# A change to a kernel

A Trainium2 kernel in raw Bass for eight cores. Each change is traced through the code before it is run; then its result is given, and at the end why.

## The inputs

From the reference program:

~~~python
D_MODEL = 2048
BATCH = 1
SEQ = 8192
DEPTH = 2
MEM_LEN = 256
HEAD_DIM = 128
N_MIX_HEADS = D_MODEL // HEAD_DIM
MEM_HEADS = 4
MEM_W = MEM_HEADS * HEAD_DIM
ATTN_GROUPS = ((128, 1), (512, 4), (2048, 16))
ATTN_HEADS = N_MIX_HEADS - MEM_HEADS
HEADS_PER_GROUP = ATTN_HEADS // len(ATTN_GROUPS)
ATTN_W = ATTN_HEADS * HEAD_DIM
ATTN_OUT_W = HEADS_PER_GROUP * HEAD_DIM
BLK = 128
SGU_GROUPS = ATTN_HEADS
SGU_GROUP_DIM = HEAD_DIM
SGU_W = SGU_GROUPS * SGU_GROUP_DIM
SGU_CHUNK = 128
ROT_DIM = HEAD_DIM // 4
ROPE_THETA = 500000.0
FFN_HIDDEN = ((8 * D_MODEL // 3 + 255) // 256) * 256
NORM_EPS = 1e-6
LN_EPS = 1e-5
NEG_INF = -1e30
kernel_name = 'hybrid_dilated_attn_gmlp_memory_trunk'
def setup_inputs(seed: int = 0) -> dict:
    key = jax.random.key(seed)
    ks = jax.random.split(key, 24)
    n_a = (DEPTH + 1) // 2
    n_b = DEPTH // 2
    def dense(k, shape, fan_in):
        return jax.random.normal(k, shape, jnp.float32) * (fan_in ** -0.5)
    def gain(k, shape):
        return 1.0 + 0.02 * jax.random.normal(k, shape, jnp.float32)
    def small(k, shape):
        return 0.02 * jax.random.normal(k, shape, jnp.float32)
    x = jax.random.normal(ks[0], (BATCH, SEQ, D_MODEL), jnp.float32)
    mem = jax.random.normal(ks[1], (BATCH, MEM_LEN, D_MODEL), jnp.float32)
    offset = jax.random.randint(ks[2], (BATCH, 1), 0, 4096, dtype=jnp.int32)
    positions = offset + jnp.arange(SEQ, dtype=jnp.int32)[None, :]
    return {
        'x': x,
        'mem': mem,
        'positions': positions,
        'mix_norm': gain(ks[3], (DEPTH, D_MODEL)),
        'mem_norm': gain(ks[4], (DEPTH, D_MODEL)),
        'w_mem_kv': dense(ks[5], (DEPTH, D_MODEL, 2 * MEM_W), D_MODEL),
        'ffn_norm': gain(ks[6], (DEPTH, D_MODEL)),
        'w_gate': dense(ks[7], (DEPTH, D_MODEL, FFN_HIDDEN), D_MODEL),
        'w_up': dense(ks[8], (DEPTH, D_MODEL, FFN_HIDDEN), D_MODEL),
        'w_down': dense(ks[9], (DEPTH, FFN_HIDDEN, D_MODEL), FFN_HIDDEN),
        'attn_w_in': dense(ks[10], (n_a, D_MODEL, 3 * ATTN_W + MEM_W), D_MODEL),
        'attn_w_out': dense(ks[11], (n_a, ATTN_OUT_W + MEM_W, D_MODEL), ATTN_OUT_W + MEM_W),
        'sgu_w_in': dense(ks[12], (n_b, D_MODEL, 2 * SGU_W + MEM_W), D_MODEL),
        'sgu_ln_g': gain(ks[13], (n_b, SGU_W)),
        'sgu_ln_b': small(ks[14], (n_b, SGU_W)),
        'sgu_w_spatial': dense(ks[15], (n_b, SGU_GROUPS, SGU_CHUNK, SGU_CHUNK), SGU_CHUNK),
        'sgu_b_spatial': gain(ks[16], (n_b, SGU_GROUPS, SGU_CHUNK)),
        'sgu_w_out': dense(ks[17], (n_b, SGU_W + MEM_W, D_MODEL), SGU_W + MEM_W),
        'final_norm': gain(ks[18], (D_MODEL,)),
    }
~~~

## The kernel

This version passes the check below. Parts that the changes do not touch are left out, as marked.

~~~python
import heapq
import numpy as np
import concourse.bass as bass
import concourse.mybir as mybir
from contextlib import ExitStack
from concourse.bass_utils import run_bass_kernel_spmd
F32 = mybir.dt.float32
BF16 = mybir.dt.bfloat16
F16 = mybir.dt.float16
I32 = mybir.dt.int32
AF = mybir.ActivationFunctionType
ALU = mybir.AluOpType
NCORES = 8
TOK = 1024
DM = 2048
FF = 5632
HALO = 2688
EPS = 1e-6
LN_EPS = 1e-5
KB = 1024
# ... lines 21 to 23 left out
class Op:
    __slots__ = ("eng", "ins", "wr", "dur", "deps", "raw", "prio", "slot", "cnt", "pos", "start",
                 "end", "cons", "after", "follow", "nd", "lat", "tbl", "waits", "sig", "clk", "ready")
class Prog:
# ... lines 28 to 34 left out
        self.prio = 0.0
# ... lines 36 to 45 left out
        o.eng, o.dur, o.slot, o.lat, o.tbl = eng, dur, slot, lat, tbl
# ... lines 47 to 49 left out
        o.prio = self.prio if prio is None else prio
# ... lines 51 to 80 left out
        o.after = list(after)
# ... lines 82 to 200 left out
    def build(self):
# ... lines 202 to 211 left out
        with ExitStack() as es:
# ... lines 213 to 216 left out
            def replay(e):
                def body(eng):
                    for o in self.order[e]:
                        for key, d in o.waits:
                            eng.wait_ge(sems[key], 16 * d.cnt if d.slot is not None else cnt[d])
# ... lines 222 to 238 left out
class Buf:
    def __init__(self, nc, name, off, nbytes, dt, parts=128, arena=None):
        self.off, self.nbytes = off, nbytes
# ... lines 242 to 252 left out
    def r(self, lo=0, hi=None):
        hi = self.n if hi is None else hi
        return ("S", self.off + lo * self.es, self.off + hi * self.es)
    def r3(self, nb, stride, lo, hi):
        return [("S", self.off + (b * stride + lo) * self.es, self.off + (b * stride + hi) * self.es) for b in range(nb)]
XB = [("g3", 0, 512), ("g3", 1, 512), ("g3", 2, 512), ("g3", 3, 512), ("g2", 0, 512), ("g1", 0, 128),
      ("own", 0, 512), ("own", 1, 512)]
XOFF = np.concatenate([[0], np.cumsum([16 * b[2] for b in XB])]).tolist()
W0_V = {2: (0, 1), 1: (4, 5), 0: (8, 9)}
W0_K = {2: (2, 3), 1: (6, 7), 0: (10, 11)}
# ... lines 263 to 268 stand in the diff
           (144, 189, 128, 152, 112, 18, 175), (120, 0, 145, 11, 183, 129, 190), (113, 152, 122, 169, 129, 145, 183)],
          [(185, 9, 120, 0, 136, 17, 129), (178, 154, 185, 143, 17, 119, 136), (9, 0, 40, 126, 150, 184, 176),
# ... lines 271 to 276 left out
def build():
    nc = bass.Bass("TRN2", target_bir_lowering=False)
    P = Prog(nc)
    def din(name, shape, dt=F32):
        return nc.dram_tensor(name, list(shape), dt, kind="ExternalInput").ap()
# ... lines 282 to 284 left out
    posr = din("posr", [128, 1024], I32)
    valid_d = din("valid", [128, 21])
    invf_d = din("invf", [128, 2])
    cmat_d = din("cmat", [128, 1600])
    gT_d = din("gT", [128, 96])
    gfin_d = din("gfin", [128, DM])
    w0 = din("w0", [26, 128, 4096])
    wo0 = din("wo0", [4, 128, 4096])
    wkv = din("wkv", [8, 128, 4096])
    w1 = din("w1", [14, 128, 4096])
    wo1 = din("wo1", [8, 128, 4096])
    wgu = din("wgu", [88, 128, 4096])
    wd = din("wd", [2, 128, NFF * DM])
    lngb_d = din("lngb", [128, 24])
    bsp_d = din("bsp", [128, 1536])
    wst_d = din("wst", [128, 1536])
# ... lines 301 to 306 stand in the diff
    arenas = [(nc.alloc_sbuf_tensor_at(f"units{i}", [128, n], F16, offset=BASE + lo), lo)
              for i, (lo, n) in enumerate(((0, 24 * KB), (112 * KB, 46 * KB + 384)))]
    def unit_arena(off):
        return arenas[off >= 112 * KB]
# ... lines 311 to 313 left out
    Vh = sb("Vh", 21 * KB, 4 * HALO * 2)
    QK = [sb("QK0", 42 * KB, 12 * KB), sb("QK1", 152 * KB, 12 * KB)]
    tabC = sb("tabC", 54 * KB, 4 * KB, F32)
    tabS = sb("tabS", 58 * KB, 4 * KB, F32)
    sqq = [sb(f"sq{i}", (42 + 4 * i) * KB, 4 * KB) for i in range(3)]
    stg = [sb(f"stg{i}", (152 + 16 * i) * KB, 16 * KB) for i in range(2)]
    tang = sb("tang", 128 * KB, 4 * KB, F32)
    tki = sb("tki", 132 * KB, 4 * KB, I32)
    tkf = sb("tkf", 136 * KB, 4 * KB, F32)
    tcm = sb("tcm", 140 * KB, 4 * KB, F32)
    Vo = sb("Vo", 128 * KB, 24 * KB)
# ... lines 325 to 327 left out
    Sq = [sb(f"Sq{i}", (128 + 8 * i) * KB, 8 * KB, F16) for i in range(3)]
    fring = [sb(f"fr{i}", o_ * KB, 8 * KB, F16) for i, o_ in enumerate((112, 184, 120, 192))]
    fT = [sb(f"ft{i}", o_ * KB, 8 * KB, F16) for i, o_ in enumerate((152, 160))]
    fst = [sb(f"fs{i}", 40 * KB + 2048 * i, 2048, F16) for i in range(4)]
    snap = [sb(f"snap{i}", 168 * KB + 2048 * i, 2048, F32) for i in range(6)]
    upb = [sb(f"upb{i}", 180 * KB + 1024 * i, 1024, F16) for i in range(4)]
# ... lines 334 to 340 stand in the diff
    tV = [sb(f"tV{i}", o_ * KB, 4 * KB, F16) for i, o_ in enumerate((200, 184, 188))]
    tU = sb("tU", 40 * KB, 8 * KB, F16)
# ... lines 343 to 350 stand in the diff
    rdm = sb("rdm", 190 * KB, 2048, F32)
    pm = [sb(f"pm{i}", 195 * KB + 1024 * i, 1024) for i in range(2)]
    xnA = [sb(f"xnA{i}", 192 * KB + 4096 * i, 4096, F16) for i in range(2)]
    xnB = [sb("xnB0", 44 * KB, 4096, F16), sb("xnB1", 40 * KB, 4096, F16)]
# ... lines 355 to 360 left out
    masks = sb("masks", 202 * KB, 2432)
    o = 212832 - 3200
    gT = sb("gT_s", o, 384, F32)
# ... lines 364 to 368 left out
    cm = sb("cmat_s", o, 512)
    o += 512
    idh = sb("idh", o, 256, F16)
# ... lines 372 to 374 left out
    def bank(b):
        return psall[:, b, :]
    def bankb(b):
        return psall[:, b, :].bitcast(F16)
    def PB(b):
        return ("P", b)
    ID_R, ON_R, OW_R, MK_R = idh.r(), cm.r(0, 128), cm.r(128, 256), masks.r()
    ident = idh.ap
    ones = cm[0:128]
# ... lines 384 to 388 left out
    eps_ap = small[102:103]
    STAT0 = 128
    def kreg(k):
        return ("K", k)
# ... lines 393 to 397 left out
    def pe(ins, rd, wr, n, cnt=None, **kw):
        c = len(ins) if cnt is None else cnt
        return P.op("pe", ins, rd, wr, c * mmt(n), **kw)
    def act(f, rd, wr, n, tbl=None, **kw):
        return P.op("act", f, rd, wr, actt(n), tbl=tbl, **kw)
    def dve(f, rd, wr, n, acc=1, **kw):
        return P.op("dve", f, rd, wr, dvet(n, acc), **kw)
    def spdma(f, rd, wr, slot, mb, **kw):
        return P.op("sp", f, rd, wr, mb / 0.33, slot=slot, **kw)
    def pooldma(f, rd, wr, slot, mb, **kw):
        return P.op("pool", f, rd, wr, mb / 0.33, slot=slot, **kw)
    class Ring:
        order = (96, 104, 112, 120)
# ... lines 411 to 417 stand in the diff
            key = (at, half)
            if key not in self.bufs:
# ... lines 420 to 427 stand in the diff
        i = bk_i.get(pool, 0)
        bk_i[pool] = i + 1
        return pool[i % len(pool)]
# ... lines 431 to 434 left out
    def interleave(a, b):
        na, nb = len(a), len(b)
        j = 0
        for i, f in enumerate(a):
            f()
            while j < nb and (j + 1) * na <= (i + 1) * nb:
                b[j]()
                j += 1
        while j < nb:
# ... lines 444 to 449 stand in the diff
    spdma(lambda q: q.dma_start(out=invf, in_=invf_d), [], [kreg("invf")], "c3", 0.1)
    spdma(lambda q: q.dma_start(out=lngb, in_=lngb_d), [], [kreg("lngb")], "c4", 0.1)
# ... lines 452 to 454 left out
    def rot_tables():
# ... lines 456 to 458 left out
        for which, dst in ((0, tabS), (1, tabC)):
            src = tang
            if which == 1:
                dve(lambda v: v.tensor_scalar(out=tcm.ap, in0=tang.ap, scalar1=float(np.pi / 2), scalar2=None, op0=ALU.add),
                    [tang.r()], [tcm.r()], 1024)
                src = tcm
# ... lines 465 to 480 left out
    def rotary(b, n, dst, dreg, q, c0, st=1):
# ... lines 482 to 488 left out
        dve(lambda v: v.tensor_tensor(out=tb, in0=bank(b)[0:32, 0:n], in1=tabC.ap[qs, c0:c0 + n], op=ALU.mult),
            [PB(b), tabC.r()], [t2[i].r()], n)
        dve(lambda v: v.tensor_tensor(out=ta, in0=ta, in1=tabS.ap[qs, c0:c0 + n], op=ALU.mult),
            [t1[i].r(), tabS.r()], [t1[i].r()], n)
        dve(lambda v: v.tensor_tensor(out=dst[0:32], in0=classes(ta, st), in1=classes(tb, st), op=ALU.add), [t1[i].r(), t2[i].r()], dreg, n)
    sq_i = [0]
# ... lines 495 to 500 stand in the diff
            st_i[0] += 1
            sg, step, base = stg[sid], n, 0
        else:
            sid, sg, step, base = 2 + own, hT, TOK, own * n
        ri = rs_i[0] % 2
        rs_i[0] += 1
        rb = rsb[ri]
        b = nextbank((6, 7))
        def quarter(qd):
# ... lines 510 to 547 stand in the diff
                dve(lambda v: v.tensor_copy(out=keep_rs.ap, in_=rb[0:n]), [rb.r(0, n)], [keep_rs.r()], n)
            return dmas
        def scale(k):
            def f():
                lo = k * step + base
                dst = sg[lo:lo + n]
                f_ = lambda v: v.scalar_tensor_tensor(out=dst, in0=dst, scalar=gT[g0 + k:g0 + k + 1], in1=rb[0:n], op0=ALU.mult, op1=ALU.mult)
                if own is None:
                    dve(f_, [sg.r(lo, lo + n), rb.r(0, n), gT.r()], [sg.r(lo, lo + n)], n)
                else:
                    dve(f_, [sg.r(lo, lo + n), rb.r(0, n), gT.r()], [sg.r(lo, lo + n)], n)
            return f
        return front, [scale(k) for k in range(16)], sg
    def x_src(bi):
        n = XB[bi][2]
        return lambda qd: xT[:, XOFF[bi] + qd * 4 * n: XOFF[bi] + (qd + 1) * 4 * n]
    TILE0 = {0: 0, 1: 4, 2: 8, 3: 12, 4: 16, 5: 20}
# ... lines 565 to 596 stand in the diff
                b = nextbank(P0B)
                c0 = (hd % 2) * 128
                for hf in range(2):
                    pe([(lambda t, k=k: t.matmul(bank(b)[:, 0:n], w[k * 256 + c0:k * 256 + c0 + 128], hb[k * n:(k + 1) * n],
                                                 start=(k == 0), stop=(k == 15))) for k in range(hf * 8, hf * 8 + 8)],
                       [w.r(), hb.r(hf * 8 * n, (hf + 1) * 8 * n)], [PB(b)], n)
                t0 = TILE0[bi] * 128
                lo = hd * HALO + t0
# ... lines 605 to 611 stand in the diff
        if gi == 2:
            return strided(row, 8, j, 0, 128)
        if gi == 1:
# ... lines 615 to 617 left out
    def own_v(gi):
        units = []
        def unit(j):
            def f():
                ws = [weights(("v", gi, h), w0[W0_V[gi][h]]) for h in range(2)]
                b = nextbank(P0B)
                for hf in range(2):
                    pe([(lambda t, k=k, hf=hf: t.matmul(
                        bank(b), own_tile(hT[k * TOK:(k + 1) * TOK], gi, j), ws[hf][(k % 8) * 512:(k % 8 + 1) * 512],
                        start=(hf == 0 and k == 0), stop=(hf == 1 and k == 15))) for k in range(hf * 8, hf * 8 + 8)],
                       [ws[hf].r(), hT.r(hf * 8 * TOK, (hf + 1) * 8 * TOK)], [PB(b)], 512)
                lo = (gi * 8 + j) * 512
                act(lambda a: a.copy(out=Vo[lo:lo + 512], in_=bank(b)), [PB(b)], [Vo.r(lo, lo + 512)], 512)
            return f
        return [unit(j) for j in range(8)]
    def mem_units(layer, mT, KT, VT):
        units = []
        def kunit(m):
            def f():
                w = weights(("mk", layer, m // 2), wkv[layer * 4 + m // 2])
                b = nextbank(P0B)
                c0 = (m % 2) * 128
                pe([(lambda t, k=k: t.matmul(bank(b)[:, 0:256], w[k * 256 + c0:k * 256 + c0 + 128], mT[k * 256:(k + 1) * 256],
                                             start=(k == 0), stop=(k == 15))) for k in range(16)],
                   [w.r(), mT.r(0, 4096)], [PB(b)], 256)
                act(lambda a: a.copy(out=KT[m * 256:(m + 1) * 256], in_=bank(b)[:, 0:256]), [PB(b)],
                    [KT.r(m * 256, (m + 1) * 256)], 256)
            return f
        def vunit(mt):
            def f():
                ws = [weights(("mv", layer, h), wkv[layer * 4 + 2 + h]) for h in range(2)]
                b = nextbank(P0B)
                for hf in range(2):
                    pe([(lambda t, k=k, hf=hf: t.matmul(bank(b), mT[(hf * 8 + k) * 256 + mt * 128:(hf * 8 + k) * 256 + mt * 128 + 128],
                                                 ws[hf][k * 512:(k + 1) * 512], start=(hf == 0 and k == 0), stop=(hf == 1 and k == 7)))
                        for k in range(8)], [ws[hf].r(), mT.r(0, 4096)], [PB(b)], 512)
                act(lambda a: a.copy(out=VT[mt * 512:(mt + 1) * 512], in_=bank(b)), [PB(b)],
                    [VT.r(mt * 512, (mt + 1) * 512)], 512)
            return f
        return [kunit(m) for m in range(4)] + [vunit(mt) for mt in range(2)]
    def qk_units(s):
        qk = QK[s % 2]
        units = []
        def unit(gi, c, th):
            def f():
                w = weights(("qk", s, gi), w0[W0_S + s * 3 + gi])
                b = nextbank(OB)
                proj(b, 512, [(lambda t, k=k: t.matmul(
                    bank(b), w[k * 256 + c * 128:k * 256 + c * 128 + 128], hT[k * TOK + th * 512:k * TOK + th * 512 + 512],
                    start=(k == 0), stop=(k == 15))) for k in range(16)], [w.r()] + hT.r3(16, TOK, th * 512, th * 512 + 512))
                lo = (gi * 2 + c) * TOK
                st = (1, 4, 8)[gi] if c else 16
                m = 512 // st
                dst = qk[lo:lo + TOK].rearrange("p (r m) -> p r m", r=st)[:, :, th * m:(th + 1) * m] if st > 1 else qk[lo + th * 512:lo + th * 512 + 512]
                rotary(b, 512, dst, qk.r3(st, 2 * m, lo + th * m, lo + (th + 1) * m), 1 + th, 512, st)
            return f
        for gi in range(3):
# ... lines 675 to 678 left out
    def qm_units():
        def unit(m, th):
            def f():
                w = weights(("qm", m // 2), w0[W0_QM[m // 2]])
                c = m % 2
                b = nextbank(OB)
                proj(b, 512, [(lambda t, k=k: t.matmul(
                    bank(b), w[k * 256 + c * 128:k * 256 + c * 128 + 128], hT[k * TOK + th * 512:k * TOK + th * 512 + 512],
                    start=(k == 0), stop=(k == 15))) for k in range(16)], [w.r()] + hT.r3(16, TOK, th * 512, th * 512 + 512))
                lo = m * TOK + th * 512
                act(lambda a: a.copy(out=qmT[lo:lo + 512], in_=bank(b)), [PB(b)], [qmT.r(lo, lo + 512)], 512)
            return f
        return [unit(m, th) for m in range(4) for th in range(2)]
    OB = (0, 1)
# ... lines 693 to 737 stand in the diff
    def mem1(k):
        sl = slice(k * 256, (k + 1) * 256)
# ... lines 740 to 756 stand in the diff
    pm_i = [0]
    ma_i = [0]
    def mem_attn(layer, m, q_ap, q_reg, dst, dst_regs):
        memKT, memV, pt = memKTs[layer], memVs[layer], pts[layer]
        if layer:
            scb, (accb, denb) = (4, 5), (6, 7)
            rv, rr = rdm.ap, rdm.r()
            shp = lambda a: a.rearrange("p (a t) -> p a t", t=128)
        else:
            scb, (accb, denb) = (2, 3), ((4, 5), (6, 7))[ma_i[0] % 2]
            ro = (ma_i[0] % 2) * 512
            rv, rr = rden0[ro:ro + 512], rden0.r(ro, ro + 512)
# ... lines 769 to 771 left out
        for mt in range(2):
            sb_ = nextbank(scb)
# ... lines 774 to 795 left out
    def attend(s):
        qk, pt, rden = QK[s % 2], pts[0], rden0
        Q = [qk[gi * 2 * TOK:gi * 2 * TOK + TOK] for gi in range(3)]
        K = [qk[(gi * 2 + 1) * TOK:(gi * 2 + 2) * TOK] for gi in range(3)]
        touched = set()
        state = {"prev": None}
# ... lines 802 to 811 stand in the diff
            pt_i[0] += 1
            q = pm[pm_i[0] % 2]
# ... lines 814 to 817 left out
            offs = []
            for (kv, q_ap, nq, pvs) in items:
                mm.append(lambda t, c=c, kv=kv, q_ap=q_ap, nq=nq: t.matmul(bank(sb_)[:, c:c + nq], kv[0], q_ap, start=True, stop=True))
                offs.append(c)
                rdk += kv[3]
                rdv += kv[4]
# ... lines 824 to 830 stand in the diff
            mi = m_ap.unsqueeze(1).to_broadcast([128, nrep, w_]) if nrep > 1 else m_ap.unsqueeze(1)
            dve(lambda v: v.tensor_tensor(out=po, in0=pi, in1=mi, op=ALU.mult), [p.r(0, tot), MK_R], [q.r(0, tot)], tot, 2)
            def pv():
                mm2 = []
                for (kv, q_ap, nq, pvs), off in zip(items, offs):
# ... lines 836 to 852 left out
        def g1_item(kt):
            kv = kv_h(20) if kt < 0 else kv_o(0, kt)
# ... lines 855 to 871 left out
        for rb in range(2):
# ... lines 873 to 882 left out
    def x_load(t, after=()):
# ... lines 884 to 921 left out
        (ms, ms_r), (bi, bi_r) = last, bias
# ... lines 923 to 934 left out
        for _ in range(3):
# ... lines 936 to 938 left out
        lo = ((tok // 512 * 2 + k // 8) * 8 + k % 8) * 512 + tok % 512
# ... lines 940 to 943 left out
    def quarter(th, hf):
        return hTq[(th * 2 + hf) * 4096:(th * 2 + hf + 1) * 4096].rearrange("p (k t) -> p k t", t=512)
    def norm_tile(xn, t, g0, early, lo, hi=2048):
# ... lines 947 to 1011 left out
    def ffn(layer, tiles_done, half_done):
        bufs = {}
        nl = [0]
# ... lines 1015 to 1017 left out
        def pump():
            prog = True
            while prog:
                prog = False
                held_ = []
                for e in list(todo_):
                    key, lo, hi, req, fn = e
# ... lines 1025 to 1031 left out
                    else:
                        held_.append((lo, hi))
        def want(key, buf, lo, hi, req, fn):
            r = buf.r(lo, hi)
            todo_.append((key, r[1], r[2], req, fn))
        def retire(*keys):
# ... lines 1038 to 1050 stand in the diff
                [w.r(0, 3072)], [T.r(0, 2048)], 2048, 2)
            dve(lambda v: v.tensor_tensor(out=T[2048:3072], in0=w[2048:3072], in1=T[0:1024], op=ALU.subtract),
# ... lines 1053 to 1059 left out
        def steps(p):
            w, T = bufs[p], fT[p % 2]
            X, Y, V = {0: (0, 1, 6), 1: (3, 4, 7), 2: (2, 5, 1)}.get(p, ((0, 1, 2), (3, 4, 5))[p % 2])
            sb_ = fst[p % 4]
# ... lines 1064 to 1072 left out
            def hidden(th, g_src, g_reg, u):
                sg = take(sgb, sg_i)
# ... lines 1075 to 1110 left out
        U = {(g, tp): (sb(f"u{layer}_{g}_{tp}", int(UPLACE[layer][g][tp][0] * KB), DGROUPS[g][1] * 512, F16, unit_arena(UPLACE[layer][g][tp][0] * KB)),
                       sb(f"v{layer}_{g}_{tp}", int(UPLACE[layer][g][tp][1] * KB), DGROUPS[g][1] * 384, F16, unit_arena(UPLACE[layer][g][tp][1] * KB))) for g in range(3) for tp in range(4)}
        steps_ = [(g, jp) for g in range(3) for jp in range(2)]
        BS = {(n, k): sb(f"b{layer}_{n}_{k}", o_ * KB, DGROUPS[steps_[n][0]][1] * 512, F16) for n in range(6) for k, o_ in zip(BKEYS, BPLACE[layer][n])}
# ... lines 1115 to 1125 left out
            def load():
                spdma(lambda q: q.dma_start(out=u.ap, in_=hid[tp][:, f0 * 256:(f0 + G) * 256]),
                      [kreg(f"hid{f0 + k}") for k in range(G)], [u.r()], f"u{tp}", G * 0.066)
# ... lines 1129 to 1145 left out
            def load(key):
                o_ = base + ("B11", "B21", "B12", "B22").index(key) * w_
                b_ = BS[n, key]
                want((n, key), b_, 0, w_, [], lambda: pooldma(lambda q: q.dma_start(out=b_.ap, in_=wd[layer][:, o_:o_ + w_]),
                                                              [U[0, 3][0].r()] if n == 1 else [], [b_.r()],
                                                              f"b{key}", G * 0.131))
# ... lines 1152 to 1168 left out
        def dsets(n, tps):
# ... lines 1170 to 1181 left out
            def prod(b, a_, u, key, first, last):
                f, rg, _ = a_
                w = BS[n, key]
                pe([(lambda t, k=k: t.matmul(bank(b), f(u, k), w[k * 512:(k + 1) * 512], start=(first and k == 0), stop=(last and k == hG - 1),
                                             skip_group_check=True)) for k in range(hG)], [w.r()] + rg(u), [PB(b)], 512)
            j1, j2 = 2 * jp, 2 * jp + 1
            for i, (b, a_, key, first, last, dt, j) in enumerate((
# ... lines 1189 to 1192 left out
                for tp in tps:
# ... lines 1194 to 1200 left out
                    if jp == 1 and i in (2, 4, 5, 6):
                        retire((("U2", "U1", "U", "U3")[(2, 4, 5, 6).index(i)], g, tp))
# ... lines 1203 to 1205 left out
                assert not any(a < r[2] and r[1] < e for a, e in live.values())
# ... lines 1207 to 1212 stand in the diff
                tsum(p + 1)
# ... lines 1214 to 1237 left out
            if p == NFF - 2:
                break
# ... lines 1240 to 1245 stand in the diff
                retire(("fs", p % 4))
        for i, f in enumerate(zip(steps(NFF - 2), steps(NFF - 1))):
# ... lines 1248 to 1298 left out
        for o_, x, y_ in (("T1", "B12", "B11"), ("T2", "B22", "T1"), ("B12", "B22", "B12"), ("T4", "B21", "T2")):
# ... lines 1300 to 1375 left out
    def v_units(cb):
        B = blocks_v(cb)
# ... lines 1378 to 1390 left out
    for cb in range(3):
# ... lines 1392 to 1400 left out
        if cb == 1:
# ... lines 1402 to 1409 stand in the diff
        for t in range(8):
            ag, bo = bn_agg[:, t * 2:t * 2 + 2], t * 18
            dve(lambda v, ag=ag, bo=bo: v.bn_aggr(out=ag, in_=bn_all[:, bo:bo + 18]), [rsm.r(bo, bo + 18)], [kreg("ag%d" % t)], 18)
# ... lines 1413 to 1420 left out
        for _ in range(3):
# ... lines 1422 to 1435 left out
    def tsum_u(w):
        T = tU
# ... lines 1438 to 1442 left out
    def piece_u(w, rows, gated):
        T = tU
# ... lines 1445 to 1464 left out
        def out(c, th, src, src_r, s_=None):
# ... lines 1466 to 1496 left out
        dst, dr = g_row(g, th)
# ... lines 1498 to 1540 left out
        for hf in range(2):
# ... lines 1542 to 1604 left out
    ones = np.ones((128, 128), bool)
    own = (k <= q)
# ... lines 1607 to 1610 left out
    m1 = [by(prev, 16, 8), by(both, 16, 16), by(own, 16, 8)]
    m2 = [by(prev, 4, 32), by(both, 4, 64), by(own, 4, 32)]
# ... lines 1613 to 1625 left out
    gT = np.concatenate([np.asarray(g, np.float32).reshape(16, 128).T for g in gl], axis=1)
    half = 16
# ... lines 1628 to 1633 left out
    for gi in (2, 1, 0):
# ... lines 1635 to 1639 left out
        for gi in range(3):
# ... lines 1641 to 1647 left out
        kv = np.asarray(inp["w_mem_kv"][l], np.float32)
        pw += [_piece(kv, 0, 16, rg(0, 256)), _piece(kv, 0, 16, rg(256, 256)), _piece(kv, 0, 8, rg(512, 512)), _piece(kv, 1024, 8, rg(512, 512))]
        g_, u_ = np.asarray(inp["w_gate"][l], np.float32), np.asarray(inp["w_up"][l], np.float32)
# ... lines 1651 to 1659 left out
        pd.append(np.concatenate(pl, axis=1))
# ... lines 1661 to 1667 left out
        p1.append(np.concatenate([_piece(w1, 0, 8, a), _piece(w1, 0, 8, b), _piece(w1, 1024, 8, b), _piece(w1, 1024, 8, a)], axis=1))
# ... lines 1669 to 1718 left out
~~~

## The check

Each version is built for the chip and then run in the instruction-level simulator with its race detector on. The run must end, and the outputs must be finite and agree with the reference within bounds. A version can fail by a data race, a semaphore race, a deadlock, NaN or inf, wrong values, a read of memory that it has not written, or a refusal by the build. The simulator fills memory that was never written with NaN and refuses most reads of bytes that still belong to an earlier tile. The race detector takes semaphore waits and drains, with what follows from them, as order. Queue order serves between TensorE's matmuls and transposes, except in the row-tile case below; on another engine it does not order a compute instruction's write after an earlier compute instruction's read, whatever the distance. It also counts as data races, when nothing orders them, two engines on one PSUM bank and 32-partition quadrant, reads included; two matmuls from different row tiles of one tiling mode into one bank and quadrant; and two Pool instructions in which different Q7 cores both read or both write the same 16 partitions, the cores being counted from each operand's start partition. A wait on an engine's compute instruction covers its earlier compute instructions. Most reads of SBUF or PSUM bytes last written under another tensor's name are refused, padding included.

## Change 1, to the kernel above

~~~diff
--- before.py
+++ after.py
@@ -263,6 +263,7 @@
 W0_QM = (12, 13)
 W0_S = 14
 NFF = FF // 128
+MEM1_AT = (5, 10, 15, 20)
 DGROUPS = [(0, 14), (14, 16), (30, 14)]
 BKEYS = ("B11", "B21", "B12", "B22", "T1", "T2", "T4")
 BPLACE = [[(185, 7, 121, 0, 136, 17, 128), (114, 178, 185, 168, 121, 18, 136), (128, 10, 112, 0, 175, 18, 120),
@@ -301,6 +302,7 @@
     y = nc.dram_tensor("y", [TOK, DM], F32, kind="ExternalOutput").ap()
     mk1d = nc.dram_tensor("mk1d", [128, 1024], F16).ap()
     mv1d = nc.dram_tensor("mv1d", [128, 1024], BF16).ap()
+    m1x = nc.dram_tensor("m1x", [128, 4096], F16).ap()
     hid = nc.dram_tensor("hid", [4, 128, NFF * 256], F16).ap()
     def sb(name, off, nbytes, dt=BF16, arena=None):
         return Buf(nc, name, off, nbytes, dt, arena=arena)
@@ -334,7 +336,11 @@
     sgb = [sb(f"sgb{i}", 200 * KB + 1024 * i, 1024, F16) for i in range(3)]
     gfin = sb("gfin", 134 * KB, 8 * KB, F32)
     G1 = sb("G1", 152 * KB, 32 * KB, F16)
-    memT1p = sb("memT1p", 160 * KB, 8 * KB)
+    memT1p = sb("memT1p", 160 * KB, 8 * KB, F16)
+    memT1 = sb("memT1", 32 * KB, 8 * KB, F16)
+    mst = [sb("mst", 203 * KB, 1024, F16), sb("msv", 203 * KB, 1024)]
+    rsh = sb("rsh", 197 * KB, 256, F32)
+    wsrc = sb("wsrc", 192 * KB, 1024)
     Btab = sb("Btab", 32 * KB, 6 * KB, F32)
     wsT = sb("wsT", 200 * KB, 3 * KB, F16)
     onesh = sb("onesh", 188 * KB, 256, F16)
@@ -343,8 +349,6 @@
     snv = sb("snv", 152 * KB, 32 * KB, F32)
     snapU = [sb(f"snu{i}", (192 + 2 * i) * KB, 2 * KB, F32) for i in range(4)]
     ut = [sb(f"ut{i}", o_ * KB, KB, F16) for i, o_ in enumerate((203, 38, 39))]
-    mkt = sb("mkt", 176 * KB, 2 * KB, F16)
-    mvt = sb("mvt", 178 * KB, 2 * KB)
     memKTs = [sb("memKT0", 180 * KB, 2048), sb("memKT1", 184 * KB, 2048, F16)]
     memVs = [sb("memV0", 182 * KB, 2048), sb("memV1", 186 * KB, 2048)]
     pts = [[sb(f"pt{l}_{i}", o_ * KB + 1024 * i, 1024) for i in range(3 - l)] for l, o_ in enumerate((192, 188))]
@@ -411,7 +415,7 @@
         n = 0
         bufs = {}
         gen = {}
-        def load(self, src, half=False, at=None):
+        def load(self, src, half=False, at=None, parts=1):
             if at is None:
                 at = self.order[self.n % 4]
                 self.n += 1
@@ -420,8 +424,12 @@
                 self.bufs[key] = sb(f"ring{at}_{int(half)}", at * KB, 8 * KB, F16 if half else BF16)
             self.gen[at] = self.gen.get(at, 0) + 1
             rb = self.bufs[key]
-            pooldma(lambda g: g.dma_start(out=rb.ap, in_=src), [], [rb.r()], f"w{at}", 2.1)
-            return rb
+            if parts == 1:
+                pooldma(lambda g: g.dma_start(out=rb.ap, in_=src), [], [rb.r()], f"w{at}", 2.1)
+                return rb
+            n = rb.n // parts
+            return rb, [(lambda i=i: pooldma(lambda g: g.dma_start(out=rb[i * n:(i + 1) * n], in_=src[:, i * n:(i + 1) * n]), [],
+                                             [rb.r(i * n, (i + 1) * n)], f"w{at}_{i}", 2.1 / parts)) for i in range(parts)]
     R = Ring()
     bk_i = {}
     def nextbank(pool):
@@ -444,6 +452,8 @@
             b[j]()
             j += 1
     dve(lambda v: v.memset(eps_ap, EPS), [], [kreg("eps")], 1)
+    dve(lambda v: v.memset(ones, 1.0), [], [ON_R], 128)
+    dve(lambda v: v.memset(wsrc.ap, 1.0), [], [wsrc.r()], 512)
     act(lambda a: a.activation(out=small[254:255], in_=eps_ap, func=AF.Ln), [kreg("eps")], [kreg("warm")], 1, tbl="exp")
     spdma(lambda q: q.dma_start(out=gT.ap, in_=gT_d), [], [gT.r()], "c1", 0.1)
     spdma(lambda q: q.dma_start(out=validb, in_=valid_d), [], [kreg("valid")], "c2", 0.1)
@@ -495,6 +505,21 @@
     rs_i = [0]
     st_i = [0]
     ACC = float(DM) ** -0.5
+    def square(src, reg, n, sq, shape):
+        so = shape(sq[0:4 * n])
+        act(lambda a: a.activation(out=so, in_=src, func=AF.Square, scale=ACC), reg, [sq.r(0, 4 * n)], 4 * n)
+    def add_sq(x, y_, lo, n):
+        dve(lambda v: v.tensor_tensor(out=x[0:n], in0=x[0:n], in1=y_[lo:lo + n], op=ALU.add),
+            [x.r(0, n), y_.r(lo, lo + n)], [x.r(0, n)], n, 2)
+    def squares(quarter, qreg, n, shape):
+        tot, tmp = sqq[sq_i[0] % 2], sqq[2]
+        sq_i[0] += 1
+        square(quarter(0), qreg(0), n, tot, shape)
+        for qd in range(1, 4):
+            square(quarter(qd), qreg(qd), n, tmp, shape)
+            add_sq(tot, tmp, 0, 4 * n)
+        add_sq(tot, tot, 2 * n, 2 * n)
+        return tot
     def norm_T(src_of, n, g0, keep_rs=None, own=None):
         if own is None:
             sid = st_i[0] % 2
@@ -510,38 +535,15 @@
             return sg.ap.rearrange("p (k t) -> p k t", t=step)[:, qd * 4:qd * 4 + 4, base:base + n] if own is not None else sg[qd * 4 * n:(qd + 1) * 4 * n]
         def qreg(qd):
             return [sg.r(k * step + base, k * step + base + n) for k in range(qd * 4, qd * 4 + 4)]
-        def front(after=(), pre=True):
+        def front(after=()):
             dmas = []
             for qd in range(4):
                 dst = quarter(qd)
-                if not pre and qd == 1:
-                    pooldma(lambda g: g.dma_start(out=cm.ap, in_=cmat_d[:, 128:384]), [], [cm.r()], "c0", 0.15)
-                    pooldma(lambda g: g.dma_start(out=masks.ap, in_=cmat_d[:, 384:1600]), [], [masks.r(), kreg("cm")], "c7", 0.35)
-                    pooldma(lambda g: g.dma_start(out=idh.ap, in_=cmat_d[:, 0:128]), [], [idh.r()], "c6", 0.1)
                 dmas.append(pooldma(lambda g, dst=dst, qd=qd: g.dma_start(out=dst, in_=src_of(qd)), [],
                                     qreg(qd), f"x{sid}_{qd}", 4 * n * 512 / 1e6, after=after))
-            for hf in range(2):
-                bufs = []
-                for qq in range(2):
-                    qd = hf * 2 + qq
-                    sq = sqq[sq_i[0] % 3]
-                    sq_i[0] += 1
-                    bufs.append(sq)
-                    so = sq[0:4 * n] if own is None else sq[0:4 * n].rearrange("p (k t) -> p k t", t=n)
-                    act(lambda a, so=so, qd=qd: a.activation(out=so, in_=quarter(qd), func=AF.Square, scale=ACC),
-                        qreg(qd), [sq.r(0, 4 * n)], 4 * n)
-                A_, B_ = bufs
-                if not pre:
-                    for i_, sq in enumerate(bufs):
-                        pe([(lambda t, j=j, sq=sq, hf=hf, i_=i_: t.matmul(bank(b)[:, 0:n], ones, sq[j * n:(j + 1) * n],
-                                                                          start=(hf == 0 and i_ == 0 and j == 0), stop=(hf == 1 and i_ == 1 and j == 3)))
-                            for j in range(4)], [sq.r(0, 4 * n), ON_R], [PB(b)], n)
-                    continue
-                dve(lambda v, A_=A_, B_=B_: v.tensor_tensor(out=A_[0:4 * n], in0=A_[0:4 * n], in1=B_[0:4 * n], op=ALU.add),
-                    [A_.r(0, 4 * n), B_.r(0, 4 * n)], [A_.r(0, 4 * n)], 4 * n, 2)
-                pe([(lambda t, j=j, A_=A_, hf=hf: t.matmul(bank(b)[:, 0:n], ones, A_[j * n:(j + 1) * n],
-                                                           start=(hf == 0 and j == 0), stop=(hf == 1 and j == 3)))
-                    for j in range(4)], [A_.r(0, 4 * n), ON_R], [PB(b)], n)
+            tot = squares(lambda qd: quarter(qd), qreg, n, (lambda so: so) if own is None else (lambda so: so.rearrange("p (k t) -> p k t", t=n)))
+            pe([(lambda t, j=j: t.matmul(bank(b)[:, 0:n], ones, tot[j * n:(j + 1) * n], start=(j == 0), stop=(j == 1))) for j in range(2)],
+               [tot.r(0, 2 * n), ON_R], [PB(b)], n)
             act(lambda a: a.activation(out=rb[0:n], in_=bank(b)[:, 0:n], func=AF.Ln, bias=eps_ap), [PB(b), kreg("eps")], [rb.r(0, n)], n, tbl="exp")
             act(lambda a: a.activation(out=rb[0:n], in_=rb[0:n], func=AF.Exp, scale=-0.5), [rb.r(0, n)], [rb.r(0, n)], n, tbl="exp")
             if keep_rs is not None:
@@ -565,32 +567,77 @@
     QUAD = {0: (0, 0), 1: (1, 0), 2: (2, 0), 3: (3, 0), 4: (0, 512), 5: (3, 512), 6: (1, 512), 7: (2, 512)}
     P0B = (0, 1, 2, 3, 4, 5)
     held = {}
+    PLAN = {("v", 2): (96, 104), ("k", 2): (112, 120), ("v", 1): (112, 120), ("k", 1): (96, 104), ("v", 0): (112, 120), ("k", 0): (96, 104),
+            ("qk", 0): (96, 104, 96), ("mk", 0): (112, 120), ("mv", 0): (112, 120), ("qm",): (104, 96),
+            ("qk", 1): (112, 120, 104), ("qk", 2): (96, 112, 120), ("qk", 3): (104, 96, 104)}
     def weights(key, src):
         if key not in held:
-            rb = R.load(src)
+            rb = R.load(src, at=PLAN[key[:-1]][key[-1]])
             held[key] = (rb, R.gen[rb.off // KB])
         rb, g = held[key]
         assert R.gen[rb.off // KB] == g, key
         return rb
+    def halo_in(bi):
+        n = XB[bi][2]
+        sid = st_i[0] % 2
+        st_i[0] += 1
+        sg = stg[sid]
+        src = x_src(bi)
+        b = nextbank((6, 7))
+        tot, tmp = sqq[sq_i[0] % 2], sqq[2]
+        sq_i[0] += 1
+        c0, nt = TILE0[bi], n // 128
+        rv, rk = rsh[c0:c0 + nt], rsh[32 + c0:32 + c0 + nt]
+        rv_r, rk_r = rsh.r(c0, c0 + nt), rsh.r(32 + c0, 32 + c0 + nt)
+        def load(qd):
+            lo, hi = qd * 4 * n, (qd + 1) * 4 * n
+            return pooldma(lambda g: g.dma_start(out=sg[lo:hi], in_=src(qd)), [], [sg.r(lo, hi)], f"x{sid}_{qd}", 4 * n * 512 / 1e6)
+        def prep(qd):
+            lo, hi = qd * 4 * n, (qd + 1) * 4 * n
+            square(sg[lo:hi], [sg.r(lo, hi)], n, tmp if qd else tot, lambda so: so)
+            for k in range(qd * 4, qd * 4 + 4):
+                dve(lambda v, k=k: v.tensor_scalar(out=sg[k * n:(k + 1) * n], in0=sg[k * n:(k + 1) * n], scalar1=gT[k:k + 1], scalar2=None, op0=ALU.mult),
+                    [sg.r(k * n, (k + 1) * n), gT.r()], [sg.r(k * n, (k + 1) * n)], n, 4)
+            if qd:
+                add_sq(tot, tmp, 0, 4 * n)
+        def factor():
+            add_sq(tot, tot, 2 * n, 2 * n)
+            pe([(lambda t, j=j, tt=tt: t.matmul(bank(b)[:, tt:tt + 1], tot[j * n + tt * 128:j * n + tt * 128 + 128], ones[:, 0:1],
+                                                start=(j == 0 and tt == 0), stop=(j == 1 and tt == nt - 1), skip_group_check=True))
+                for tt in range(nt) for j in range(2)], [tot.r(0, 2 * n), ON_R], [PB(b)], 128)
+            act(lambda a: a.activation(out=rv, in_=bank(b)[:, 0:nt], func=AF.Ln, bias=eps_ap), [PB(b), kreg("eps")], [rv_r], nt, tbl="exp")
+            act(lambda a: a.activation(out=rv, in_=rv, func=AF.Exp, scale=-0.5), [rv_r], [rv_r], nt, tbl="exp")
+            dve(lambda v: v.tensor_scalar(out=rk, in0=rv, scalar1=128 ** -0.5, scalar2=None, op0=ALU.mult), [rv_r], [rk_r], nt)
+        return sg, load, [lambda qd=qd: prep(qd) for qd in range(4)] + [factor]
     def halo_units(bi, hb):
         kind, _, n = XB[bi]
         gi = {"g3": 2, "g2": 1, "g1": 0}[kind]
-        units = []
+        def v_mm(b, tt, k0):
+            w = weights(("v", gi, k0 // 8), w0[W0_V[gi][k0 // 8]])
+            pe([(lambda t, k=k, w=w: t.matmul(bank(b), hb[k * n + tt * 128:k * n + tt * 128 + 128],
+                                         w[(k % 8) * 512:(k % 8 + 1) * 512], start=(k == 0), stop=(k == 15)))
+                for k in (k0, k0 + 1)],
+               [w.r(k0 % 8 * 512, k0 % 8 * 512 + 1024)] + [hb.r(k * n + tt * 128, k * n + tt * 128 + 128) for k in (k0, k0 + 1)], [PB(b)], 512)
+        def v_out(b, tt):
+            tile = TILE0[bi] + tt
+            dst = Vh.ap.rearrange("p (s t c) -> p s t c", s=4, c=128)[:, :, tile, :]
+            act(lambda a: a.activation(out=dst, in_=bank(b).rearrange("p (s c) -> p s c", c=128), func=AF.Copy, scale=rsh[tile:tile + 1]),
+                [PB(b), rsh.r(tile, tile + 1)], Vh.r3(4, HALO, tile * 128, tile * 128 + 128), 512)
         def vunit(tt):
             def f():
-                ws = [weights(("v", gi, h), w0[W0_V[gi][h]]) for h in range(2)]
                 b = nextbank(P0B)
                 for k0 in range(0, 16, 2):
-                    w = ws[k0 // 8]
-                    pe([(lambda t, k=k, w=w: t.matmul(bank(b), hb[k * n + tt * 128:k * n + tt * 128 + 128],
-                                                 w[(k % 8) * 512:(k % 8 + 1) * 512], start=(k == 0), stop=(k == 15)))
-                        for k in (k0, k0 + 1)],
-                       [w.r()] + [hb.r(k * n + tt * 128, k * n + tt * 128 + 128) for k in (k0, k0 + 1)], [PB(b)], 512)
-                tile = TILE0[bi] + tt
-                dst = Vh.ap.rearrange("p (s t c) -> p s t c", s=4, c=128)[:, :, tile, :]
-                act(lambda a: a.copy(out=dst, in_=bank(b).rearrange("p (s c) -> p s c", c=128)), [PB(b)],
-                    Vh.r3(4, HALO, tile * 128, tile * 128 + 128), 512)
+                    v_mm(b, tt, k0)
+                v_out(b, tt)
             return f
+        def v_quarters():
+            bs = [nextbank(P0B) for _ in range(n // 128)]
+            for qd in range(4):
+                for tt, b in enumerate(bs):
+                    for k0 in (qd * 4, qd * 4 + 2):
+                        v_mm(b, tt, k0)
+            for tt, b in enumerate(bs):
+                v_out(b, tt)
         def kunit(hd):
             def f():
                 w = weights(("k", gi, hd // 2), w0[W0_K[gi][hd // 2]])
@@ -605,7 +652,7 @@
                 q, cc = QUAD[bi]
                 rotary(b, n, KTh[lo:lo + n], [KTh.r(lo, lo + n)], q, cc)
             return f
-        return [vunit(t) for t in range(n // 128)], [kunit(h) for h in range(4)]
+        return [v_quarters] if bi == 0 else [vunit(t) for t in range(n // 128)], [kunit(h) for h in range(4)]
     def strided(row, st, r, m0, n):
         return row.rearrange("p (m r) -> p r m", r=st)[:, r, m0:m0 + n]
     def own_tile(row, gi, j):
@@ -693,45 +740,50 @@
     def xnorm(bi):
         kind, th, n = XB[bi]
         return norm_T(x_src(bi), n, 0, own=th if kind == "own" else None)
-    n0 = xnorm(0)
-    n0[0](pre=False)
-    weights(("v", 2, 0), w0[W0_V[2][0]])
-    weights(("v", 2, 1), w0[W0_V[2][1]])
-    spdma(lambda q: q.dma_start(out=tki.ap, in_=posr), [kreg("cm")], [tki.r()], "c5", 0.5)
+    H = [halo_in(bi) for bi in range(6)]
+    def run(fs):
+        for f in fs:
+            f()
+    parts = []
+    for h in range(2):
+        rb, ld = R.load(w0[W0_V[2][h]], at=PLAN["v", 2][h], parts=2)
+        held["v", 2, h] = (rb, R.gen[rb.off // KB])
+        parts += ld
+    for qd in range(4):
+        parts[qd]()
+        H[0][1](qd)
     for h in range(2):
         weights(("k", 2, h), w0[W0_K[2][h]])
-    for f in n0[1]:
-        f()
+    spdma(lambda q: q.dma_start(out=tki.ap, in_=posr), [H[0][0].r(0, 2048)], [tki.r()], "c5", 0.5)
+    WB = 7
+    warm = [P.op("pe", lambda t: t.matmul(bank(WB), ones, wsrc.ap, start=True, stop=True), [ON_R, wsrc.r()], [], 0.43, prio=1e9)
+            for _ in range(40)]
+    run(H[0][2])
     rot_tables()
-    WB = 5
-    warm = [P.op("pe", lambda t: t.matmul(bank(WB), ones, masks[0:512], start=True, stop=True), [ON_R, masks.r(0, 512)], [], 0.43, prio=1e9)
-            for _ in range(24)]
-    n1 = xnorm(1)
-    n1[0]()
-    v_, k_ = halo_units(0, n0[2])
-    interleave(v_ + k_, n1[1])
-    n2, no0 = xnorm(2), xnorm(6)
-    d2 = n2[0]()
+    def loads(bi):
+        return [H[bi][1](qd) for qd in range(4)]
+    loads(1)
+    v_, k_ = halo_units(0, H[0][0])
+    interleave(v_ + k_, H[1][2])
+    no0, no1 = xnorm(6), xnorm(7)
+    d2 = loads(2)
     no0[0](after=d2[3:])
-    v_, k_ = halo_units(1, n1[2])
-    interleave(v_ + k_, n2[1] + no0[1])
-    n3, no1 = xnorm(3), xnorm(7)
-    d3 = n3[0]()
+    v_, k_ = halo_units(1, H[1][0])
+    interleave(v_ + k_, H[2][2] + no0[1])
+    d3 = loads(3)
     no1[0](after=d3[3:])
-    v_, k_ = halo_units(2, n2[2])
-    interleave(v_ + k_, n3[1] + no1[1])
-    n4 = xnorm(4)
-    n4[0]()
-    v_, k_ = halo_units(3, n3[2])
-    interleave(v_ + own_v(2), n4[1])
-    for f in k_:
-        f()
-    n5 = xnorm(5)
-    n5[0]()
-    interleave(own_v(1), n5[1])
-    v_, k_ = halo_units(4, n4[2])
-    for f in v_ + k_:
-        f()
+    pooldma(lambda g: g.dma_start(out=masks.ap, in_=cmat_d[:, 384:1600]), [], [masks.r()], "c7", 0.62)
+    pooldma(lambda g: g.dma_start(out=cm[128:256], in_=cmat_d[:, 256:384]), [], [OW_R], "c0", 0.1)
+    pooldma(lambda g: g.dma_start(out=idh.ap, in_=cmat_d[:, 0:128]), [], [idh.r()], "c6", 0.1)
+    v_, k_ = halo_units(2, H[2][0])
+    interleave(v_ + k_, H[3][2] + no1[1])
+    loads(4)
+    v_, k_ = halo_units(3, H[3][0])
+    interleave(v_ + k_ + own_v(2), H[4][2])
+    loads(5)
+    interleave(own_v(1), H[5][2])
+    v_, k_ = halo_units(4, H[4][0])
+    run(v_ + k_)
     nm = norm_T(lambda qd: memT_d[:, qd * 1024:(qd + 1) * 1024], 256, 64, keep_rs=rsm)
     nm[0]()
     mraw = nm[2]
@@ -740,17 +792,15 @@
         dve(lambda v: v.scalar_tensor_tensor(out=memT1p[sl], in0=mraw[sl], scalar=gT[80 + k:81 + k], in1=rsm.ap, op0=ALU.mult, op1=ALU.mult),
             [mraw.r(sl.start, sl.stop), rsm.r(), gT.r()], [memT1p.r(sl.start, sl.stop)], 256)
         nm[1][k]()
-    interleave(own_v(0), [lambda k=k: mem1(k) for k in range(16)])
-    v_, k_ = halo_units(5, n5[2])
+    v_, k_ = halo_units(5, H[5][0])
+    ov = own_v(0)
     qk0 = qk_units(0)
     mu = mem_units(0, nm[2], memKTs[0], memVs[0])
-    mu1 = mem_units(1, memT1p, mkt, mvt)
-    for f in v_ + qk0[0:4] + k_ + qk0[4:8] + mu[0:4] + qk0[8:12] + mu[4:6] + mu1:
-        f()
-    spdma(lambda q: q.dma_start(out=mk1d, in_=mkt.ap), [mkt.r()], [kreg("mk1d")], "m1", 0.26)
-    spdma(lambda q: q.dma_start(out=mv1d, in_=mvt.ap), [mvt.r()], [kreg("mv1d")], "m2", 0.26)
-    for f in qm_units():
-        f()
+    qm = qm_units()
+    run(v_ + ov[0:4] + k_ + ov[4:8])
+    interleave(qk0[0:8], [lambda k=k: mem1(k) for k in range(16)])
+    spdma(lambda q: q.dma_start(out=m1x, in_=memT1p.ap), [memT1p.r()], [kreg("m1x")], "m1", 0.52)
+    run(mu[0:4] + qk0[8:12] + qm[0:4] + mu[4:6] + qm[4:8])
     pt_i = [0]
     su_i = [0]
     mem_last = [None]
@@ -802,10 +852,10 @@
         def kv_h(tile):
             lo, lv = s * HALO + tile * 128, (3 - s) * HALO + tile * 128
             return (KTh[lo:lo + 128], Vh[lv:lv + 128], vbf_h[:, tile:tile + 1].to_broadcast([128, 128]), [KTh.r(lo, lo + 128)],
-                    [Vh.r(lv, lv + 128), kreg("vbf")])
+                    [Vh.r(lv, lv + 128), kreg("vbf")], tile)
         def kv_o(gi, j):
             lo = (gi * 8 + j) * 512 + (3 - s) * 128
-            return (K[gi][:, j * 128:(j + 1) * 128], Vo[lo:lo + 128], ones, [], [Vo.r(lo, lo + 128), ON_R])
+            return (K[gi][:, j * 128:(j + 1) * 128], Vo[lo:lo + 128], ones, [], [Vo.r(lo, lo + 128), ON_R], None)
         def batch(gi, items, masks):
             sb_ = nextbank((2, 3))
             p = pt[pt_i[0] % 3]
@@ -824,7 +874,16 @@
                 c += nq
             tot = c
             pe(mm, rdk, [PB(sb_)], tot // len(mm))
-            act(lambda a: a.activation(out=p[0:tot], in_=bank(sb_)[:, 0:tot], func=AF.Exp, scale=128 ** -0.5), [PB(sb_)], [p.r(0, tot)], tot, tbl="exp")
+            runs = []
+            for (kv, q_ap, nq, pvs), off in zip(items, offs):
+                if kv[5] is None and runs and runs[-1][2] is None:
+                    runs[-1][1] = off + nq
+                else:
+                    runs.append([off, off + nq, kv[5]])
+            for lo, hi, tile in runs:
+                sc = 128 ** -0.5 if tile is None else rsh[32 + tile:33 + tile]
+                act(lambda a, lo=lo, hi=hi, sc=sc: a.activation(out=p[lo:hi], in_=bank(sb_)[:, lo:hi], func=AF.Exp, scale=sc),
+                    [PB(sb_)] + ([] if tile is None else [rsh.r(32 + tile, 33 + tile)]), [p.r(lo, hi)], hi - lo, tbl="exp")
             m_ap, nrep, w_ = masks
             pi = p[0:tot].rearrange("p (a b) -> p a b", b=w_)
             po = q[0:tot].rearrange("p (a b) -> p a b", b=w_)
@@ -1038,13 +1097,45 @@
             for k in keys:
                 del live[k]
             pump()
+        jobs = []
+        for p in range(NFF):
+            jobs.append(p)
+            if layer == 0 and p in MEM1_AT:
+                jobs.append(("m", MEM1_AT.index(p)))
+        jat = {j: i for i, j in enumerate(jobs)}
+        def slot_of(i):
+            return i % 4 if i < len(jobs) - 3 else (2, 3, 0)[i - len(jobs) + 3]
         def rslot(p):
-            return p % 4 if p < NFF - 3 else (2, 3, 0)[p - NFF + 3]
+            return slot_of(jat[p])
         def load_upto(done):
-            while nl[0] < NFF and max([q for q in range(nl[0]) if rslot(q) == rslot(nl[0])], default=-1) <= done:
-                rb = bufs[nl[0]] = fring[rslot(nl[0])]
-                pooldma(lambda g_, rb=rb, src=wgu[layer * NFF + nl[0]]: g_.dma_start(out=rb.ap, in_=src), [], [rb.r()], f"f{rslot(nl[0])}", 2.1)
-                nl[0] += 1
+            i = nl[0]
+            done = jat.get(done, -1)
+            while i < len(jobs) and max([q for q in range(i) if slot_of(q) == slot_of(i)], default=-1) <= done:
+                j = jobs[i]
+                rb = bufs[j] = fring[slot_of(i)]
+                src = wkv[4 + j[1]] if isinstance(j, tuple) else wgu[layer * NFF + j]
+                pooldma(lambda g_, rb=rb, src=src: g_.dma_start(out=rb.ap, in_=src), [], [rb.r()], f"f{slot_of(i)}", 2.1)
+                i += 1
+            nl[0] = i
+        def mem1_kv(x):
+            w = bufs["m", x]
+            def one(c):
+                b = 6 + c
+                if x < 2:
+                    pe([(lambda t, k=k: t.matmul(bank(b)[:, 0:256], w[k * 256 + c * 128:k * 256 + c * 128 + 128], memT1[k * 256:(k + 1) * 256],
+                                                 start=(k == 0), stop=(k == 15))) for k in range(16)], [w.r(), memT1.r()], [PB(b)], 256)
+                    so, sr, m = mst[0][c * 256:(c + 1) * 256], mst[0].r(c * 256, (c + 1) * 256), 2 * x + c
+                    act(lambda a: a.copy(out=so, in_=bank(b)[:, 0:256]), [PB(b)], [sr], 256)
+                    spdma(lambda q: q.dma_start(out=mk1d[:, m * 256:(m + 1) * 256], in_=so), [sr], [kreg(f"mk1d{m}")], f"mk{c}", 0.07)
+                else:
+                    pe([(lambda t, k=k: t.matmul(bank(b), memT1[((x - 2) * 8 + k) * 256 + c * 128:((x - 2) * 8 + k) * 256 + c * 128 + 128],
+                                                 w[k * 512:(k + 1) * 512], start=(x == 2 and k == 0), stop=(x == 3 and k == 7)))
+                        for k in range(8)], [w.r(), memT1.r()], [PB(b)], 512)
+                    if x == 3:
+                        act(lambda a: a.copy(out=mst[1].ap, in_=bank(b)), [PB(b)], [mst[1].r()], 512)
+                        spdma(lambda q: q.dma_start(out=mv1d[:, c * 512:(c + 1) * 512], in_=mst[1].ap), [mst[1].r()], [kreg(f"mv1d{c}")], "mk0", 0.13)
+            for c in range(2):
+                one(c)
         def tsum(p):
             w, T = bufs[p], fT[p % 2]
             dve(lambda v: v.tensor_tensor(out=T[0:2048], in0=w[1024:3072], in1=w[0:2048], op=ALU.subtract),
@@ -1207,6 +1298,8 @@
         def hold(key, buf):
             live[key] = buf.r()[1:]
         load_upto(-1)
+        if layer == 0:
+            spdma(lambda q: q.dma_start(out=memT1.ap, in_=m1x), [kreg("m1x")], [memT1.r()], "m1", 0.52)
         tsum(0)
         for p in range(NFF):
             if p + 1 < NFF:
@@ -1240,6 +1333,10 @@
             for f in todo:
                 f()
             load_upto(p)
+            if ("m", MEM1_AT.index(p) if p in MEM1_AT else -1) in jat:
+                x = MEM1_AT.index(p)
+                mem1_kv(x)
+                load_upto(("m", x))
             if p == NFF - 7 or p == NFF - 3:
                 retire(("fr", rslot(p)))
             if p >= NFF - 4:
@@ -1402,8 +1499,8 @@
             wq0 = R.load(w1[12], True, at=112)
             wu = {0: R.load(w1[6], True, at=120)}
     wq1 = R.load(w1[13], True, at=32)
-    spdma(lambda q: q.dma_start(out=memKTs[1].ap, in_=mk1d), [kreg("mk1d")], [memKTs[1].r()], "m1", 0.26)
-    spdma(lambda q: q.dma_start(out=memVs[1].ap, in_=mv1d), [kreg("mv1d")], [memVs[1].r()], "m2", 0.26)
+    spdma(lambda q: q.dma_start(out=memKTs[1].ap, in_=mk1d), [kreg(f"mk1d{m}") for m in range(4)], [memKTs[1].r()], "m1", 0.26)
+    spdma(lambda q: q.dma_start(out=memVs[1].ap, in_=mv1d), [kreg(f"mv1d{m}") for m in range(2)], [memVs[1].r()], "m2", 0.26)
     pooldma(lambda g: g.dma_start(out=wsT.ap, in_=wst_d), [], [wsT.r()], "l1a", 0.8)
     def ln_all():
         agr = kreg("agg")
~~~

### Trace

1. Hunks in order.
- `MEM1_AT`: four FFN trips given to memory work.
- DRAM `m1x`.
- New names `memT1` (32 KB), `mst`/`msv` (203 KB), `rsh` (197 KB), `wsrc` (192 KB); `memT1p` becomes F16; `mkt`/`mvt` removed.
- `Ring.load(parts=)`: new slots `w96_0` to `w104_1`.
- DVE memsets of `ones` and `wsrc`.
- `squares` restructures `norm_T`, and `ones` now sums two slices.
- `PLAN` places ring loads; `halo_in` and `halo_units` delay the RMS factor into `rsh`.
- New prologue: 40 warm matmuls on bank 7, late loads of masks, `cm[128:256]` and `idh`.
- Layer-1 memory goes through `m1x`.
- `kv_h`/`kv_o` gain a sixth entry; the exp is split into runs.
- FFN ring runs over `jobs`; `mem1_kv` uses banks 6 and 7 and slots `mk0`, `mk1`.
- Reloads depend on per-piece keys.

2. Ring generations: can the assert `R.gen[...] == g` fire? Emission order: v2 on 96, 104 (g1); k2 on 112, 120 (g1). Halos 0 to 3 and `own_v(2)` finish with those before `own_v(1)` takes 112, 120 (g2). Halo 4 reads v1 and then loads k1 on 96, 104 (g2). Halo 5 and `own_v(0)` take v0 on 112, 120 (g3) and k0 on 96, 104 (g3); `v_ + ov[0:4] + k_ + ov[4:8]` disturbs neither. qk0 takes 96, 104 (g4). mk takes 112, 120 (g4). qk0 piece 2 takes 96 (g5) after piece 0 is done. qm takes 104 (g5), mv 112, 120 (g5), and qm piece 1 takes 96 (g6) after `qk0[8:12]`. For step 3 the plan is (104, 96, 104), the third after the first has finished if its pieces go in `gi` order. No stale generation shows.

3. Split load: `n = 4096 // 2 = 2048`, so a part holds four k of 512 columns. `v_quarters` trip qd uses k 4qd to 4qd+3, which is half qd//2, part qd%2. The loop issues `parts[qd]` as v0p0, v0p1, v1p0, v1p1. `v_mm` declares `w.r(k0 % 8 * 512, k0 % 8 * 512 + 1024)`: k0=6 gives 3072 to 4096, inside part 1. Each part has its own slot, so two in-flight parts never fill one semaphore count.

4. Staging: `st_i` gives halos 0 to 5 stg0, stg1, and so on. `loads(2)` (stg0) is emitted after halo 0's units, `loads(3)` after halo 1's, `loads(4)` after halo 2's, `loads(5)` after halo 3's. `nm` gets `st_i` 6, hence stg0, after halo 4's units; it fills 152 to 160 KB, and `memT1p` is 160 to 168 KB, disjoint. `mem1` reads `mraw` before `nm[1][k]()` scales it, and `mu` comes after all sixteen. The tki DMA's declared read of stg0 only orders it.

5. Squares: `tot` alternates sqq[0] and sqq[1], with `tmp` sqq[2]. Could halo 2 and `no0` (`sq_i` 6, also sqq[0]) mix? `no0[0](...)` emits its whole front before the interleave holding `H[2][2]`. `no1` and halo 3 share sqq[1] in the same manner. `nm` (8) uses sqq[0] after halo 4's factor. Sums: four quarters fold into 4n columns, then 2n, then two slices; 16 squares are covered, scaled by 1/2048 through ACC.

6. Factor matmul, n=512: outputs `bank(b)[:, tt:tt+1]`, with start only at tt=0, j=0. Does tt=1, j=0 without start accumulate on old data? The Trainium skill's PSUM page says `first_mm` clears the written bits over the whole 2 KiB bank on the written quadrants; column 1's bits are clear and it overwrites, then j=1 adds. For n=128, nt=1, start and stop fall on j=0 and j=1. The 128 output partitions are the tokens of a tile, since `tot` is lhsT. ACT then reads nt columns, all written.

7. Where the factor is used: V tokens sit on output partitions, so `scale=rsh[tile:tile + 1]` is per token. Scores use `kv[0]` as lhsT, so keys sit on partitions and `rsh[32 + tile]` (already times 128 ** -0.5) is right; rotary is linear. The gains are applied in `prep` with `gT[k:k + 1]`, after the square has read the same bytes in program order. Tiles run 0 to 20, so indices reach 52 of 64. All rows are written by six factors before `attend`. ACT takes [128,1] scale pointers. Runs: own items merge only with own neighbours, and `kv[5]` 0 is tested with `is None`, so tile 0 is kept. Every column of p is covered. How the `pv` lines use `kv` is left out.

8. Warm matmuls: bank 7 with an empty write list, so nothing orders them against bank 7's users. `halo_in` deals banks 6, 7, 6, 7, 6, 7, so halo 1's factor is the first user of bank 7 that ACT reads. Can a warm matmul fall after it? `prio=1e9` presumably makes them fillers. Halo 1's factor needs four weight parts (4.2), halo 0 (4.2), k weights (4.2) and halo 1 (4.2): 16.8 units at 0.33, about 50 µs. Warm work is 40 × 0.43, about 17 µs, ready from two memsets. Halo 0's V matmuls are 64, roughly 14 µs, and DMA-bound. The slack is ample, so all warm matmuls precede the factor in the TensorE queue. ACT's wait on that factor then covers the earlier ones. The scheduler body is left out, so this is a margin, not a proof. Bank 5 would have met `P0B`; bank 7 avoids that.

9. Constants: `ones` is `cm[0:128]`, now from a memset, and `cm[128:256]` comes from `cmat_d[:, 256:384]`, the same source as in the old contiguous load. Masks and `idh` keep their sources and precede `attend`. `kreg("cm")` loses its writer and its printed reader together.

10. FFN ring, layer 0: 48 jobs. p=5 is job 5 and m0 job 6 (slot 2, previous user job 2). m1 is job 12, m2 18, m3 24; p ≥ 21 is job p+4. At p=5, `tsum(6)` needs job 7 on slot 3, whose predecessor 3 was freed by `load_upto(3)`. After p=5, `load_upto(5)` then `load_upto(("m", 0))` lets job 10 into slot 2. Last jobs 45, 46, 47 take 2, 3, 0; `rslot(37)` is 41 % 4 = 1 and `rslot(41)` is 2, equal to before, so the retire keys match. Layer 1 has 44 jobs and the old mapping.

11. `mem1_kv`: x=0,1 write K columns m=2x+c from `wkv[4 + x]`. x=2 opens banks 6 and 7 at p=15 and x=3 closes them at p=20. Does anything start there in between? `steps` for p ≥ 3 uses (0,1,2) or (3,4,5); 6 and 7 appear only for p=0 and p=1. V lhsT at x=3, k=7, c=1 ends at (15·256)+256 = 4096, in bounds. Operands are both F16; fring loads are casting Pool DMAs, which the Trainium skill's DMA page ties to GpSimd.

12. Staging `mst`: 203 to 204 KB, beside sgb (200 to 203 KB). K at x=1 rewrites c's half after the `mk{c}` DMA, a tracked overlap. x=3 writes `msv` fully, then DMAs it; c=1's ACT waits for c=0's DMA, so `mk0` has one DMA in flight. The bytes are read under the name last written. Slot `m1`: the store, then `memT1`'s load through `m1x`, then the K reload through `mk1d`; a chain.

13. Placement: `memT1` at 32 to 40 KB must last until p=20. fst begins at 40 KB, and the T2 at 18 KB that can reach 34 KB belongs to the down phase. `rsh` at 197 KB clears pm (195 to 197 KB). Lines 355 to 360, with `rden0` and the rotary buffers, are left out.

14. Weighing: ring generations, factor accumulation, scales, job slots and semaphore reuse all close. The riskiest new access is the untracked warm write on bank 7, closed by halo 1's factor being tens of microseconds later and in the same TensorE queue. Hidden placement near 197 and 32 KB remains the residual doubt. The forecast is a pass.

Verdict before the run: it passes the check (chance of passing: 77 in 100).

### Result

The version passed the check. It also gave the right result on a Trainium2 chip.

## Why change 1 passed

A near version read memory that it had not written, or went out of bounds:

~~~text
RuntimeError: Attempt to read data for sbuf tensor rsh_98 (id: 61) accessed memory that's potentially conflicting with
  - xs_45 (line 245, 
~~~

From that version to this one:

~~~diff
--- before.py
+++ after.py
@@ -340,5 +340,5 @@
     memT1 = sb("memT1", 32 * KB, 8 * KB, F16)
     mst = [sb("mst", 203 * KB, 1024, F16), sb("msv", 203 * KB, 1024)]
-    rsh = sb("rsh", 62 * KB, 256, F32)
+    rsh = sb("rsh", 197 * KB, 256, F32)
     wsrc = sb("wsrc", 192 * KB, 1024)
     Btab = sb("Btab", 32 * KB, 6 * KB, F32)
@@ -1120,5 +1120,5 @@
         def mem1_kv(x):
             w = bufs["m", x]
-            for c in range(2):
+            def one(c):
                 b = 6 + c
                 if x < 2:
@@ -1135,4 +1135,6 @@
                         act(lambda a: a.copy(out=mst[1].ap, in_=bank(b)), [PB(b)], [mst[1].r()], 512)
                         spdma(lambda q: q.dma_start(out=mv1d[:, c * 512:(c + 1) * 512], in_=mst[1].ap), [mst[1].r()], [kreg(f"mv1d{c}")], "mk0", 0.13)
+            for c in range(2):
+                one(c)
         def tsum(p):
             w, T = bufs[p], fT[p % 2]
~~~

The easiest place to break is `rsh`, written early by six `factor` calls and read until the last `attend` exp: V's scale reads `rsh[tile:tile + 1]`, and attention reads `rsh[32 + tile:33 + tile]`. Its bytes must stay its own from the prologue through attention.

`rsh = sb("rsh", 197 * KB, 256, F32)` does that as far as printed: `pts[0]` takes 192 to 195 KB, `pm` 195 to 197 KB, and `wsrc` 192 to 193 KB. `fring` and `xnA` also cover 197 KB; the pass shows no refused read from them.

The near version had it at 62 KB, just past `tabS` (58 to 62 KB). Its message names a read of `rsh_98` conflicting with `xs_45`, so bytes at 62 KB were last written as `xs`. The declaration of `xs` is left out; the likely pair is an x load issued during attention and a later exp's scale read. The deciding rule, from the check and the message, is that most reads of bytes last written under another tensor's name are refused, this read of `rsh` among them.

Separately, `def one(c)` gives each trip its own `c`, `b` and `so`. The lambdas run later, in `replay`, so a bare loop would leave both trips with c = 1 (not run: the near version stopped on the read).

The trace in hindsight. The forecast was right. Step 13 touched the deciding placement but checked 197 KB only against `pm`, and step 14 called it residual doubt. False in step 13: "T2 at 18 KB that can reach 34 KB". `BS` buffers are `DGROUPS[...][1] * 512` bytes, at most 8 KB, so T2 at 18 KB ends at 26 KB; `memT1` stays clear by more.

Steps 2 to 7 and 9 to 12 recount correctly on the printed lines. Step 8 rests on an unseen scheduler and a time margin; the pass settles it for the simulated schedule. Step 14's doubt about 197 KB is settled by the pass as well. Step 11 did not test whether `mem1_kv`'s lambdas keep their own `c`, which `one(c)` ensures.

To carry over. When a change defers a factor into a small buffer read much later, compare its bytes with every tensor written before the last read. When lambdas replay later, check that each trip binds its own loop variables.
